# A change to a kernel

A Trainium2 kernel in raw Bass. Each change is traced through the code before it is run; then its result is given, and at the end why.

## The inputs

From the reference program:

~~~python
D_MODEL = 1024
BATCH = 1
SEQ = 1024
DEPTH = 1
BLOCK = 128
FOX_HEADS = 8
FOX_HD = 64
SWA_HEADS = 8
SWA_KV = 2
SWA_HD = 64
WINDOW = 128
POOL_WINDOWS = (2, 4, 8, 16)
POOL_GROUPS = 4
POOL_GW = 128
POOL_W = POOL_GROUPS * POOL_GW
CONV_W = 512
CONV_K = 31
N_BRANCH = 4
PEER_HEADS = 8
PEER_DQ = 256
N_KEYS = 128
N_EXPERTS = N_KEYS * N_KEYS
PEER_TOPK = 16
PEER_CHUNK = 128
LN_EPS = 1e-5
ALPHA = (2 * DEPTH) ** 0.25
BETA = (8 * DEPTH) ** -0.25
IN_SIZES = (FOX_HEADS * FOX_HD, FOX_HEADS * FOX_HD, FOX_HEADS * FOX_HD, FOX_HEADS,
            SWA_HEADS * SWA_HD, SWA_KV * SWA_HD, SWA_KV * SWA_HD,
            POOL_W, 2 * CONV_W, N_BRANCH * D_MODEL)
D_IN = 3 * FOX_HEADS * FOX_HD + FOX_HEADS + SWA_HEADS * SWA_HD + 2 * SWA_KV * SWA_HD + POOL_W + 2 * CONV_W + N_BRANCH * D_MODEL
kernel_name = "fox_pool_conv_swa_peer_deepnorm_hybrid"
_drawn_inputs = setup_inputs
def setup_inputs(seed: int = 0) -> dict:
    key = jax.random.key(seed)
    ks = jax.random.split(key, 32)
    n = lambda k, shape: jax.random.normal(k, shape, jnp.float32)
    L, D = DEPTH, D_MODEL
    return {
        "x": n(ks[0], (BATCH, SEQ, D)),
        "w_in": n(ks[1], (L, D, D_IN)) * D ** -0.5,
        "b_f": 3.0 + 0.5 * n(ks[2], (L, FOX_HEADS)),
        "swa_sinks": 0.5 * n(ks[3], (L, SWA_HEADS)),
        "pool_w": n(ks[4], (L, POOL_GROUPS, POOL_GW, POOL_GW)) * POOL_GW ** -0.5,
        "pool_scale": 1.0 + 0.1 * n(ks[5], (L, POOL_W)),
        "dw_w": n(ks[6], (L, CONV_K, CONV_W)) * CONV_K ** -0.5,
        "dw_b": 0.02 * n(ks[7], (L, CONV_W)),
        "conv_ln_g": 1.0 + 0.1 * n(ks[8], (L, CONV_W)),
        "conv_ln_b": 0.02 * n(ks[9], (L, CONV_W)),
        "p_fox": n(ks[10], (L, FOX_HEADS * FOX_HD, D)) * (FOX_HEADS * FOX_HD) ** -0.5 * BETA,
        "p_swa": n(ks[11], (L, SWA_HEADS * SWA_HD, D)) * (SWA_HEADS * SWA_HD) ** -0.5 * BETA,
        "p_pool": n(ks[12], (L, POOL_W, D)) * POOL_W ** -0.5 * BETA,
        "p_conv": n(ks[13], (L, CONV_W, D)) * CONV_W ** -0.5 * BETA,
        "w_out": n(ks[14], (L, D, D)) * D ** -0.5 * BETA,
        "ln1_g": 1.0 + 0.1 * n(ks[15], (L, D)),
        "ln1_b": 0.02 * n(ks[16], (L, D)),
        "peer_wq": n(ks[17], (L, D, PEER_HEADS * PEER_DQ)) * D ** -0.5,
        "peer_k1": n(ks[18], (L, N_KEYS, PEER_DQ // 2)) * (PEER_DQ // 2) ** -0.5,
        "peer_k2": n(ks[19], (L, N_KEYS, PEER_DQ // 2)) * (PEER_DQ // 2) ** -0.5,
        "peer_u": n(ks[20], (L, N_EXPERTS, D)) * D ** -0.5,
        "peer_v": n(ks[21], (L, N_EXPERTS, D)) * BETA,
        "ln2_g": 1.0 + 0.1 * n(ks[22], (L, D)),
        "ln2_b": 0.02 * n(ks[23], (L, D)),
    }
def setup_inputs(seed=0):
    import zlib
    import numpy as np
    out = dict(_drawn_inputs(seed))
    spreads = {}
    factors = {'swa_sinks': 3.414, 'dw_b': 3.362, 'conv_ln_b': 4.731, 'ln2_b': 2.923}
    for name, (base, spread) in spreads.items():
        noise = np.random.default_rng([zlib.crc32(name.encode()), seed]).standard_normal(out[name].shape)
        drawn = base * np.exp(spread * noise) if base else spread * noise
        out[name] = __import__('jax').numpy.asarray(drawn.astype(out[name].dtype))
    for name, factor in factors.items():
        out[name] = (out[name] * factor).astype(out[name].dtype)
    return out
~~~

## The kernel

This version passes the check below. Parts that the changes do not touch are left out, as marked.

~~~python
from contextlib import ExitStack
import concourse.bass as bass
from concourse import mybir
import numpy as np
ALU = mybir.AluOpType
ACT = mybir.ActivationFunctionType
AX = mybir.AxisListType
F32 = mybir.dt.float32
F16 = mybir.dt.float16
BF16 = mybir.dt.bfloat16
U32 = mybir.dt.uint32
P = 128
D = 1024
T = 1024
KD = D // P
NCH = T // P
H = 8
HD = 64
CK = 31
NB = 4
TOPK = 16
NKEY = 128
NSEL = H * TOPK
NEXP = NKEY * NKEY
ND = NCH // 2
CA = 2
DT = ND * P
NU = 2
NV = 8
# ... lines 30 to 32 left out
ALPHA = 2.0 ** 0.25
WS = 256.0
RWS = 1.0 / WS
# ... lines 36 to 43 left out
CW = 256
# ... lines 45 to 49 left out
def mm3(pe, out, a_hi, a_lo, b_hi, b_lo, first, last):
    pe.matmul(out, a_hi, b_hi, start=first, stop=False)
    pe.matmul(out, a_hi, b_lo, start=False, stop=False)
    return pe.matmul(out, a_lo, b_hi, start=False, stop=last)
def project(nc, ctx, M, A):
    sem = lambda n: ctx.enter_context(nc.semaphore(n))
    Tt, xhl, hc, cacc, wf, wh, wl, pa, pb, sq, rs = (
        M[n] for n in "T xhl hc cacc wf wh wl pa pb sq rs".split())
    ps = M["ps"]
# ... lines 59 to 70 left out
        sem(n) for n in "mean_mm centred squared sq_used conv_std normed silu".split())
# ... lines 72 to 75 left out
    xf = Tt[:, 0:KD, :]
# ... lines 77 to 86 left out
        for dst, src in M["const_loads"]:
# ... lines 88 to 95 left out
        def split(b, s):
            act.wait_ge(w_in[s], b * 8 + (16 - 8 * s))
            act.activation(wh[s][:], wf[s][:], ACT.Copy, scale=WS)
            act.activation(wf[s][:], wf[s][:], ACT.Copy, scale=WS).then_inc(w_scaled, 1)
# ... lines 100 to 179 left out
        def unit(s, half, by_token, first=False):
# ... lines 181 to 236 left out
        for half in range(2):
# ... lines 238 to 242 left out
    def _(dve):
# ... lines 244 to 272 left out
        for g in range(4):
# ... lines 274 to 276 left out
            for s in range(g + 1):
                src, dst = bufs[s % 2], bufs[(s + 1) % 2]
# ... lines 279 to 311 left out
def attention(nc, ctx, M, A):
    sem = lambda n: ctx.enter_context(nc.semaphore(n))
    Tt, ps = M["T"], M["ps"]
    cb, sb, pt, nb, rsum, ident = (M[n] for n in "cb sb pt nb rsum ident".split())
# ... lines 316 to 342 left out
    s_done, s_read, p_done = sem("scores"), sem("scores_read"), sem("probs")
# ... lines 344 to 348 left out
        sem(n) for n in "swa_scores swa_max swa_exp swa_den swa_pv swa_y".split())
# ... lines 350 to 358 left out
    def _(act):
# ... lines 360 to 365 left out
        def copy_group(g):
            kind = groups[g][0]
            bank = ps[:, 4 + g % 2, :]
# ... lines 369 to 425 left out
    def _(pe):
        def scores(u):
# ... lines 428 to 432 left out
            lo = r * HD
# ... lines 434 to 441 left out
        def turn(g):
            group_free(pe, g)
            kind = groups[g][0]
            bank = ps[:, 4 + g % 2, :]
# ... lines 446 to 462 left out
        def values(u):
# ... lines 464 to 492 left out
        def swa_scores(n):
            k0 = P if n == 0 else 0
            for h in range(H):
                r, j = h // 4, h % 4
                lo = r * HD
# ... lines 498 to 531 left out
    def _(dve):
# ... lines 533 to 545 left out
        def copy_group(g):
            kind = groups[g][0]
            bank = ps[:, 4 + g % 2, :]
# ... lines 549 to 612 left out
        def swa_finish(n):
            dve.wait_ge(ws_pv, n + 1)
            for r in range(2):
                ins = nc.vector.tensor_tensor(
# ... lines 617 to 640 left out
def merge_first(nc, ctx, M, A):
    sem = lambda n: ctx.enter_context(nc.semaphore(n))
    Tt, ps, xhl, sf, sh, sl, sg, tmp = (M[n] for n in "T ps xhl sf sh sl sg tmp".split())
# ... lines 644 to 687 left out
    def _(pe):
        for s in range(NS):
            pe.wait_ge(ready, s + 1)
            for c in range(HC):
                m = HC * s + c
                tok = slice(P * c, P * c + P)
                pe.wait_ge(free, m + 1)
                for k in range(KD):
                    ins = mm3(pe, ps[:, m % 4, 0:CW], xhl[:, 0, 0, k, tok], xhl[:, 0, 1, k, tok], sh[s % 2][:, k, :],
# ... lines 697 to 699 left out
                for j in range(4):
                    ins = mm3(pe, ps[:, 4 + m % 4, 0:CW], y[:, j, c, 0, :], y[:, j, c, 1, :], sh[s % 2][:, KD + j, :],
                              sl[s % 2][:, KD + j, :], j == 0, j == 3)
                ins.then_inc(y_mm, 1)
    @block.vector
    def _(dve):
        nc.vector.memset(tmp[0], 0.0).then_inc(free, 4)
        for t in range(3):
            dve.wait_ge(first_high, t + 1)
            third = slice(4 * t, 4 * t + 4)
            ins = nc.vector.scalar_tensor_tensor(sl[0][:, third, :], sf[0][:, third, :], WS, sh[0][:, third, :],
                                                 ALU.mult, ALU.subtract)
        ins.then_inc(ready, 1)
        for m in range(HC * NS):
# ... lines 714 to 720 left out
            dst = Tt[:, S_X1 + c, CW * cq:CW * cq + CW]
            dve.wait_ge(gate, m + 1)
            dve.wait_ge(y_mm, m + 1)
            nc.vector.scalar_tensor_tensor(dst if b == 0 else tmp[m % 2], ps[:, 4 + m % 4, 0:CW], RWS, sg[m % 4],
                                           ALU.mult, ALU.mult).then_inc(free, 1)
            if b:
                dve.wait_ge(free, m + 5)
                nc.vector.tensor_tensor(dst, dst, tmp[m % 2], ALU.add)
HALF = NCH // 2
SEQ = [("m", 0), ("m", 1), ("x", 0), ("x", 1)]
NA = len(SEQ)
SEQ += [("m", 2), ("m", 3), ("x", 2), ("m", 4), ("x", 3), ("m", 5), ("x", 4), ("m", 6), ("x", 5), ("m", 7), ("x", 6), ("x", 7)]
X_STEP = {c: i for i, (kind, c) in enumerate(SEQ) if kind == "x"}
# ... lines 734 to 747 stand in the diff
MERGE_ROWS = ITEM_ROW[NITEM]
D_ROWS = {X_STEP[c]: (MERGE_ROWS + DROW * (c - CA), MERGE_ROWS + DROW * (c - CA + 1)) for c in range(CA, NCH)}
ROW_TABLES = D_ROWS[X_STEP[NCH - 1]][1]
FIRST_PIECES = 70
ITEM_CHOICES = ((0, FIRST_PIECES, 0, 6), (1, 0, 12, 76))
def choice_items():
    at, turn = {}, {}
    for c, k0, a, b in ITEM_CHOICES:
        for i in range(b - a):
            lo, hi = k0 + (NT - k0) * i // (b - a), k0 + (NT - k0) * (i + 1) // (b - a)
            at[a + i] = (c, lo, hi)
            if lo <= 123 < hi:
                turn[a + i + 1] = c
    return at, turn
ITEM_PIECES, ITEM_EXP = choice_items()
ITEM_HID = next(m for m in range(NITEM) if ITEM_ROW[m] <= NSEL - 1 < ITEM_ROW[m + 1]) + 1
# ... lines 764 to 783 stand in the diff
    return slot, use, prev
CHOICE_BLOCKS = {4: (0, 12), 5: (14, 29), 6: (31, 53), 7: (55, 77), 2: (78, 95)}
def block_rows():
    rows, at = [], float(ROW_TABLES)
# ... lines 788 to 809 stand in the diff
    spans[3] = (max(ROW_VALUES, 560) + 4, max(ROW_VALUES, 560) + 70)
    for c, (a, b) in spans.items():
        for i in range(b - a):
            k0, k1 = NT * i // (b - a), NT * (i + 1) // (b - a)
            at.setdefault(a + i, []).append((c, k0, k1))
# ... lines 815 to 817 left out
CHOICE_AT, EXP_ROW = choice_rows()
EXP_AT = {c: block_of(n) for c, n in EXP_ROW.items() if n < ROW_VALUES}
HID_AT = {g: block_of(2 * NSEL * g + NSEL - 1) for g in range(1, ND) if 2 * NSEL * g + NSEL <= ROW_VALUES}
assert max(n for n, v in CHOICE_AT.items() if v[0][0] == 2) < 4 * NSEL - 8
assert max(n for n, v in CHOICE_AT.items() if v[0][0] == 3) < 6 * NSEL - 12
ONEHOT_AT = {}
for _w, _u in enumerate(WINDOW_AT):
    for _i in range(16):
        ONEHOT_AT[BLOCK_ROW[_u - 1 + _i]] = [(_w, 2 * _i), (_w, 2 * _i + 1)]
def ffn(nc, ctx, M, A, out):
    sem = lambda n: ctx.enter_context(nc.semaphore(n))
    Tt, ps, ident = M["T"], M["ps"], M["ident"]
    G, Q, X, xhl, hc, wof = (M[n] for n in "G Q X xhl hc_raw wof".split())
# ... lines 831 to 836 stand in the diff
    def key_tile(k):
        if k < 2:
            return Tt[:, 2 * k + 8:2 * k + 10, :].rearrange("p a c -> p (a c)")
        if k < 4:
            return hc[:, 2 * D * (k - 2):2 * D * (k - 2) + 2 * D]
        return xf[:, 2 * D * (k - 3):2 * D * (k - 3) + 2 * D] if k < 7 else G[:, 0:2 * D]
# ... lines 843 to 848 left out
    def row_t(i, a):
        at = DT * (2 * (i % 2) + a)
        return (xf[:, 0:2 * D] if i < NA else G[:, 2 * D:4 * D])[:, at:at + DT].bitcast(F16).rearrange(
            "p (a c) -> p a c", a=2)
    def row_t_tile(i, a, k):
        return row_t(i, a)[:, k // 4, P * (k % 4):P * (k % 4) + P]
    def stage(c):
# ... lines 856 to 865 stand in the diff
    def xin(c):
        return Tt[:, 14 + c, :] if c < CA else G[:, 6 * D:7 * D]
    split_in = [G[:, 3 * D * i:3 * D * i + 3 * D] for i in range(2)]
    strip = [ap.bitcast(F16).rearrange("p (h j c) -> p h j c", h=2, c=CW) for ap in split_in]
# ... lines 870 to 884 stand in the diff
    topj = spare[:, 256:512].bitcast(U32).rearrange("p (s e) -> p s e", s=2)
    keys_of = spare[:, 256:512].rearrange("p (s e) -> p s e", s=2)
    wq_in, x_in = ([sem(f"{n}{i}") for i in range(2)] for n in ("wqt_in", "xc_in"))
    wo_in, wo_kept, wo_back = [sem(f"wo_in{i}") for i in range(4)], sem("wo_kept"), sem("wo_back")
    ln_in, keys_in = sem("ln_in"), sem("keys_in")
    wo_high, wo_ready = sem("wo_high"), sem("wo_ready")
    fold_mm, fold_hi, fold_lo = sem("fold_mm"), sem("fold_hi"), sem("fold_lo")
    turned, t_hi, t_lo, mix, summed, normed = (sem(n) for n in "turned t_hi t_lo mix_mm summed normed".split())
    s_mm, s_out, s_stored, m_kept, m_in = (sem(n) for n in "s_mm s_out s_stored m_kept m_in".split())
    strip_in = [sem("split_in0"), sem("split_in1")]
# ... lines 895 to 910 stand in the diff
    block = ctx.enter_context(nc.Block())
    @block.sync
    def _(sp):
# ... lines 914 to 919 left out
        sp.dma_start(iota[:], A["iota"]).then_inc(ln_in, 16)
        for k in range(4, KD):
            sp.wait_ge(wo_ready, k - 3)
            sp.dma_start(wof[k % 4], A["w_o"][k]).then_inc(wo_in[k % 4], 16)
        sp.wait_ge(wo_ready, KD)
        sp.dma_start(ln, A["ln"][:, 0:2]).then_inc(ln_in, 16)
# ... lines 926 to 959 left out
        sp.wait_ge(used, LN_RING + 1)
        sp.dma_start(ln, A["ln"][:, 0:2]).then_inc(ln_in, 16)
        for k in range(KD):
            sp.dma_start(key_tile(k), A["folded"][k]).then_inc(m_in, 16)
        for i, (kind, c) in enumerate(SEQ[NA:]):
# ... lines 965 to 969 left out
        sp.wait_ge(s_stored, 16 * (NCH - 1))
# ... lines 971 to 973 left out
        def weights_store(w):
            sp.wait_ge(w_out, 32 * w + 32)
            for a in range(4):
                sp.dma_start(A["weights"][32 * a:32 * a + 32, :, P * w:P * w + P].rearrange("b e t -> e b t"),
                             wst[a // 2][:, 32 * (a % 2):32 * (a % 2) + 32, :]).then_inc(w_st, 16)
# ... lines 979 to 983 left out
        weights_store(1)
        choice_load(6)
# ... lines 986 to 1005 stand in the diff
            sp.dma_start(out[P * c:P * c + P, :], x1[c]).then_inc(stored, 16)
        sp.wait_ge(stored, 16 * ND)
        sp.wait_ge(sparse_stored, 16 * ND)
    @block.gpsimd
    def _(pool):
        def finished(g):
# ... lines 1012 to 1019 stand in the diff
            if r == 0:
                pool.wait_ge(chosen, g + 1)
            if R_PREV[n] >= 0:
                pool.wait_ge(used, R_PREV[n] + 1)
            e = r % NSEL
            nc.gpsimd.indirect_dma_start(
                ring[R_SLOT[n]], None, A["u" if r < NSEL else "v"],
                bass.IndirectOffsetOnAxis(ap=idx[:, g, e:e + 1], axis=0)).then_inc(landed[R_USE[n][0]], 16)
# ... lines 1028 to 1038 left out
    def _(pe):
        def turn(i):
            kind, c = SEQ[i]
# ... lines 1042 to 1091 left out
        def steps(first, last, end):
            for i in range(first, last):
                if i + 1 < end:
                    turn(i + 1)
                kind, c = SEQ[i]
# ... lines 1097 to 1106 left out
        for m in range(NITEM):
            s, cc = divmod(m, CB)
            c = CA + cc
            tok = slice(P * (c % 2), P * (c % 2) + P)
            if cc == 0:
                pe.wait_ge(strip_in[s % 2], 16 * (s // 2 + 1))
            if m >= 4:
                pe.wait_ge(product_done, m - 3)
            hi, lo = strip[s % 2][:, 0], strip[s % 2][:, 1]
            for k in range(KD):
                ins = mm3(pe, ps[:, m % 4, 0:CW], xhl[:, c // 2, 0, k, tok], xhl[:, c // 2, 1, k, tok], hi[:, k, :],
                          lo[:, k, :], k == 0, k == KD - 1)
            ins.then_inc(gate_mm, 1)
            y = yT[s % NB]
            for j in range(4):
                ins = mm3(pe, ps[:, 4 + m % 4, 0:CW], y[:, j, c, 0, :], y[:, j, c, 1, :], hi[:, KD + j, :],
                          lo[:, KD + j, :], j == 0, j == 3)
            ins.then_inc(y_mm, 1)
        pe.wait_ge(product_done, NITEM - 2)
        turn(NA)
# ... lines 1127 to 1146 stand in the diff
            if w:
                pe.wait_ge(tri_out, w)
            for f in range(3):
                m = pe.transpose(ps[:, 0, P * f:P * f + P], pick[:, w % 2, f, :], ident[:])
            m.then_inc(tri_mm, 1)
        def weight_group(w, q):
            n = 32 * w + q
            pe.wait_ge(a_done, n + 1)
            if n >= 3:
# ... lines 1156 to 1163 stand in the diff
                if u == at - 1:
                    turn_picks(w)
                if at <= u < at + 16:
                    for q in range(2 * (u - at), 2 * (u - at) + 2):
                        weight_group(w, q)
            table_block(u)
        pe.wait_ge(w_out, 32 * ND)
# ... lines 1171 to 1182 stand in the diff
        def high(i):
            act.wait_ge(turned, i + 1)
            if i >= 2:
                kind, c = SEQ[i - 2]
                act.wait_ge(*((mix, c + 1) if kind == "m" else (s_mm, 4 * c + 4)))
            act.activation(row_t(i, 0), ps[:, 0:2, :], ACT.Copy).then_inc(t_hi, 1)
        def exps(k):
            act.wait_ge(exp_in, k + 1)
            act.activation(gx[:], gx[:], ACT.Exp).then_inc(exp_out, 1)
        def steps(first, last, end):
            for i in range(first, last):
# ... lines 1194 to 1199 stand in the diff
                        if c > CA and q == 0:
                            act.wait_ge(s_stored, 16 * (c - 1))
                        act.activation(stage(c)[:, 2 * q:2 * q + 2, :], ps[:, 6 + q % 2, :].rearrange(
                            "p (a b) -> p a b", a=2), ACT.Copy, scale=RWS).then_inc(s_out, 1)
        def hid_out(g):
            act.wait_ge(used, 2 * NSEL * g + NSEL)
            act.activation(hid[:, g % 2, :], hid[:, g % 2, :], ACT.Gelu).then_inc(hid_gelu, 1)
        high(0)
        for k in range(KD):
            if k >= 4:
                act.wait_ge(wo_in[k % 4], 16)
            act.activation(wo(0, k, 0), wof[k % 4], ACT.Copy, scale=WS).then_inc(wo_high, 1)
# ... lines 1212 to 1214 left out
        for b in range(2 * H):
            col = slice(P * b, P * b + P)
            for a in range(2):
                u = 2 * b + a
                act.wait_ge(fold_mm, u + 1)
                src = ps[:, 4 + (u + 2) % 4, :].rearrange("p (j n) -> p j n", j=4)
                act.activation(first_keys[a][:, :, 0, col], src, ACT.Copy, scale=WS).then_inc(fold_hi, 1)
        steps(CA, NA, NA)
        for m in range(NITEM):
# ... lines 1224 to 1226 left out
            act.activation(sg[m % 4], ps[:, m % 4, 0:CW], ACT.Sigmoid, scale=RWS).then_inc(gate, 1)
            if m in ITEM_EXP:
                exps(CHOICES.index(ITEM_EXP[m]))
            if m == ITEM_HID:
                hid_out(0)
# ... lines 1232 to 1265 stand in the diff
            act.wait_ge(w_mm, n + 1)
            if q == 0:
                act.wait_ge(used, OLD_RING + 1)
# ... lines 1269 to 1280 stand in the diff
                    for q in range(2):
                        gated(w, q)
                if at <= u < at + 16:
                    for q in range(2 * (u - at), 2 * (u - at) + 2):
                        weights_out(w, q)
# ... lines 1286 to 1311 stand in the diff
        def layer_norm(row):
            gain, shift = ln[:, 0, :], ln[:, 1, :]
# ... lines 1314 to 1332 left out
        def low(i):
            dve.wait_ge(t_hi, i + 1)
            nc.vector.tensor_tensor(row_t(i, 1), ps[:, 0:2, :], row_t(i, 0), ALU.subtract).then_inc(t_lo, 1)
        def with_input(c):
# ... lines 1337 to 1339 left out
            dve.wait_ge(mix, c + 1)
            nc.vector.scalar_tensor_tensor(x1[c], ps[:, 2 + 2 * (c % 2):4 + 2 * (c % 2), :].rearrange("p a b -> p (a b)"),
                                           RWS, xin(c), ALU.mult, ALU.add).then_inc(summed, 1)
# ... lines 1343 to 1346 left out
        def choose(c, k):
# ... lines 1348 to 1442 left out
            elif k in (129, 132):
                s = (k - 129) // 3
                ins = nc.vector.tensor_reduce(keys_of[:, s, :], oh, AX.X, ALU.add)
                if s:
                    ins.then_inc(sc_free, 1)
                dve.drain()
            elif k == 133:
                ka, kb = keys_of[:, 0, :], keys_of[:, 1, :]
                if c >= HALF:
                    d = c - HALF
                    if d >= 2:
                        dve.wait_ge(tri_mm, d - 1)
# ... lines 1455 to 1463 left out
            elif k == 135:
                dst = pick[:, c % 2, 2, :] if c >= HALF else gg[:, c % 2, :]
                nc.vector.tensor_tensor(dst.rearrange("p (h k) -> p h k", h=H), gx[:].rearrange("p (h k) -> p h k", h=H),
                                        gsum[:].rearrange("p (h o) -> p h o", o=1).to_broadcast([P, H, TOPK]),
                                        ALU.mult).then_inc(picked if c >= HALF else chosen, 1)
                dve.drain()
# ... lines 1470 to 1492 stand in the diff
        def row(n):
            g, r = divmod(n, 2 * NSEL)
            e = r % NSEL
            for w, q in ONEHOT_AT.get(n, ()):
                onehots(w, q)
            for c, a, b in CHOICE_AT.get(n, ()):
# ... lines 1499 to 1505 stand in the diff
                dve.drain()
            src = ring[R_SLOT[n]]
            dve.wait_ge(landed[R_USE[n][0]], 16 * R_USE[n][1])
            if r < NSEL:
                nc.vector.tensor_tensor_reduce(src, src, x1[g], 1.0, 0.0, ALU.mult, ALU.add,
                                               hid[:, g % 2, e:e + 1]).then_inc(used, 1)
            elif e < 2:
                nc.vector.tensor_scalar(acc[e], src, hid[:, g % 2, e:e + 1], None, ALU.mult).then_inc(used, 1)
            else:
                dve.wait_ge(used, n - 1)
                nc.vector.scalar_tensor_tensor(acc[e % 2], src, hid[:, g % 2, e:e + 1], acc[e % 2], ALU.mult, ALU.add
                                               ).then_inc(used, 1)
# ... lines 1518 to 1527 left out
        def merge_item(m):
            s, cc = divmod(m, CB)
            cq, b = divmod(s, NB)
            dst = x1[CA + cc][:, CW * cq:CW * cq + CW]
# ... lines 1532 to 1536 left out
            if b:
                dve.wait_ge(product_done, m + 1)
                ins = nc.vector.tensor_tensor(dst, dst, tmp[m % 2], ALU.add)
                if s == NSTRIP - 1:
                    ins.then_inc(merged, 1)
        def steps(first, last, end):
            for i in range(first, last):
                kind, c = SEQ[i]
# ... lines 1545 to 1562 left out
        for b in range(2 * H):
# ... lines 1564 to 1566 left out
            for a in range(2):
                u = 2 * b + a
                dve.wait_ge(fold_hi, u + 1)
                src = ps[:, 4 + (u + 2) % 4, :].rearrange("p (j n) -> p j n", j=4)
                nc.vector.scalar_tensor_tensor(first_keys[a][:, :, 1, col], src, WS, first_keys[a][:, :, 0, col], ALU.mult,
                                               ALU.subtract).then_inc(fold_lo, 1)
        steps(CA, NA, NA)
        for m in range(NITEM):
            merge_item(m)
            c, k0, k1 = ITEM_PIECES.get(m, (0, 0, 0))
# ... lines 1577 to 1579 left out
                row(n)
        low(NA)
# ... lines 1582 to 1594 stand in the diff
def build_mix(nc, ctx, A, out):
    keep = lambda n, s, d: ctx.enter_context(nc.sbuf_tensor(n, s, d))
    M = {}
    M["T"] = keep("tiles", [P, NSLOT, T], F32)
    M["ps"] = ctx.enter_context(nc.psum_tensor("ps", [P, 8, 512], F32))
    M["ident"] = keep("ident", [P, P], F32)
    M["eps"] = keep("eps", [P, 1], F32)
    Tt = M["T"]
# ... lines 1603 to 1607 left out
    A = dict(A)
# ... lines 1609 to 1611 left out
        A[n] = nc.dram_tensor(n + "_kept", shape, F32, kind="Internal").ap()
    A["v_blocks"] = A["v"].rearrange("(b e) c -> b e c", e=P)
    with ExitStack() as early:
        sb = lambda n, s, d: early.enter_context(nc.sbuf_tensor(n, s, d))
# ... lines 1616 to 1669 left out
        G = M["G"] = sb("shared_32k", [P, 8 * D], F32)
        Q = M["Q"] = sb("scores_and_norm", [P, 4 * D], F32)
        X = M["X"] = sb("x_row", [P, D], F32)
# ... lines 1673 to 1676 left out
        M["sf"] = [ap.rearrange("p (j c) -> p j c", c=CW) for ap in (
            Tt[:, 16:19, :].rearrange("p a c -> p (a c)"), Q[:, 0:3 * D])]
        M["sg"] = [G[:, 6 * D + CW * i:6 * D + CW * i + CW] for i in range(4)]
        M["tmp"] = [G[:, 7 * D + CW * i:7 * D + CW * i + CW] for i in range(2)]
        with ExitStack() as c3:
            merge_first(nc, c3, M, A)
        for n, name, shape, dt in (
                ("iota", "iota_sb", [P, NKEY], F32),
# ... lines 1685 to 1691 stand in the diff
                ("posf", "place_parts_f", [P, 4, NSEL], F32),
                ("gx", "exponents", [P, NSEL], F32),
                ("gsum", "gate_sum", [P, H], F32)):
            M[n] = sb(name, shape, dt)
        M["kt"] = M["pick"][:, 0, 0:2, :]
        ffn(nc, early, M, A, out)
def layout(x, w_in, b_f, swa_sinks, pool_w, pool_scale, dw_w, dw_b, conv_ln_g, conv_ln_b,
# ... lines 1699 to 1708 left out
    wt = np.concatenate([cols[n] for n in "ca cg po qs qf kf ks vf vs".split()], 1)
# ... lines 1710 to 1757 left out
    A = {n: nc.dram_tensor(n, a.shape, mybir.dt.from_np(a.dtype), kind="ExternalInput").ap()
         for n, a in arrays.items()}
# ... lines 1760 to 1764 left out
~~~

## The check

Each version is built for the chip and then run in the instruction-level simulator with its race detector on. The run must end, and the outputs must be finite and agree with the reference within bounds. A version can fail by a data race, a semaphore race, a deadlock, NaN or inf, wrong values, a read of memory that it has not written, or a refusal by the build. The simulator fills memory that was never written with NaN and refuses most reads of bytes that still belong to an earlier tile.

## Change 1, to the kernel above

~~~diff
--- before.py
+++ after.py
@@ -734,14 +734,13 @@
 NSTRIP = NQ * NB
 CB = NCH - CA
 NITEM = NSTRIP * CB
-GS = 4096.0
 ROOT_GUESS = float(0x5F3759DF)
 NROW = 2 * ND * NSEL
 CHOICES = [0, 1, 4, 5, 6, 7, 2, 3]
 NT = 136
 WINDOW_AT = [14, 38, 63, 88]
 NBLK = NEXP // P
-NV, NUT = 6, 4
+NV, NUT, NP = 6, 3, 4
 DROW = 13
 ROWS_FROM = 8
 ITEM_ROW = [5 * max(m - ROWS_FROM, 0) // 3 for m in range(NITEM + 1)]
@@ -764,20 +763,21 @@
 RING_SWITCH = ROW_TABLES + 16
 def ring_tables(values):
     last = {s: -1 for s in range(5)}
-    slot, use, prev, count = [], [], [], {s: 0 for s in range(11)}
+    slot, use, prev, count = [], [], [], {s: 0 for s in range(10)}
     for n in range(NROW):
         if n == MERGE_ROWS - 8:
             del last[3], last[4]
         if n == MERGE_ROWS + 4:
             last[5] = MERGE_ROWS
         if n == RING_SWITCH:
-            last = {2: last[2], **{s: ROW_TABLES + s - 5 for s in range(6, 11)}}
+            last = {2: last[2], **{s: ROW_TABLES + s - 5 for s in range(6, 10)}}
         if n == values + 16:
-            last.update({s: values + s - 6 for s in range(11, 14)})
+            del last[9]
+            last.update({s: values + s - 6 for s in range(10, 14)})
         s = min(last, key=lambda k: (last[k], k))
         prev.append(last[s])
         last[s] = n
-        i = s if s < 11 else (0, 1, 5)[s - 11]
+        i = s if s < 10 else (0, 1, 5, 3)[s - 10]
         count[i] += 1
         slot.append(s)
         use.append((i, count[i]))
@@ -788,22 +788,27 @@
     for u in range(NBLK):
         rows.append(int(at))
         pairs = any(w - 1 <= u < w + 15 for w in WINDOW_AT)
-        left = 8.8 if any(w <= u < w + 16 for w in WINDOW_AT) else 7.1
+        left = 7.4 if any(w <= u < w + 16 for w in WINDOW_AT) else 6.0
         left -= 2.8 if pairs else 0.0
         left -= sum(0.36 * NT / (b - a) for a, b in CHOICE_BLOCKS.values() if a <= u < b)
         at += max(left, 1.0) / ROW_US
     return rows + [int(at)]
-ROW_US = 1.4
+ROW_US = 1.5
 BLOCK_ROW = block_rows()
 ROW_VALUES = BLOCK_ROW[NBLK]
 R_SLOT, R_USE, R_PREV = ring_tables(ROW_VALUES)
 OLD_RING = max(n for n in range(NROW) if R_SLOT[n] in (0, 1, 5))
+Q_RING = max(n for n in range(NROW) if R_SLOT[n] == 9)
 LN_RING = max(n for n in range(NROW) if R_SLOT[n] in (3, 4))
 def block_of(n):
     return max(u for u in range(NBLK) if BLOCK_ROW[u] <= n)
-PRODUCT_AT = {}
+PRODUCT_ROW = [ROW_VALUES + 2 + (NROW - 26 - ROW_VALUES) * j // NBLK for j in range(NBLK)]
+PRODUCT_AT, LOW_AT = {}, {}
 for _j in range(NBLK):
-    PRODUCT_AT.setdefault(ROW_VALUES + 2 + (NROW - 26 - ROW_VALUES) * _j // NBLK, []).append(_j)
+    PRODUCT_AT.setdefault(PRODUCT_ROW[_j], []).append(_j)
+for _u in range(NBLK):
+    LOW_AT.setdefault(ROW_TABLES + _u if _u < 3 else max(BLOCK_ROW[_u] + 1, ROW_TABLES + 3), []).append(("u", _u))
+    LOW_AT.setdefault(PRODUCT_ROW[_u] + 4, []).append(("v", _u))
 def choice_rows():
     at, turn = {}, {}
     spans = {c: (BLOCK_ROW[a], BLOCK_ROW[b]) for c, (a, b) in CHOICE_BLOCKS.items()}
@@ -831,6 +836,8 @@
     xf = xhl[:].rearrange("p s h k t -> p (s h k t)").bitcast(F32)
     sco, ln = Q[:, 0:2 * D], Q[:, 2 * D:4 * D].rearrange("p (a c) -> p a c", a=2)
     acc = [Tt[:, 20 + a, :] for a in range(2)]
+    def pair(ap):
+        return ap.bitcast(F16).rearrange("p (h n) -> p h n", h=2)
     def pairs(ap):
         return ap.bitcast(F16).rearrange("p (k h n) -> p k h n", h=2, n=2 * D)
     first_keys = [pairs(G[:]), pairs(Tt[:, 14:22, :].rearrange("p a c -> p (a c)"))]
@@ -856,10 +863,12 @@
         flat = sco if c == 0 else Q[:, 2 * D:4 * D] if c < CA else G[:, 4 * D:6 * D]
         return flat.rearrange("p (k n) -> p k n", k=KD)
     wst = [ap.rearrange("p (i t) -> p i t", t=P) for ap in (xf, G[:])]
-    vt = [xf[:, D * j:D * j + D] for j in range(NV)]
-    wt = [xf[:, D * NV + DT * j:D * NV + DT * j + DT] for j in range(4)]
+    vt = [xf[:, D * j:D * j + D] for j in range(NP)]
+    vp = [pair(xf[:, D * (NP + j):D * (NP + j) + D]) for j in range(NP)]
+    wp = [pair(Tt[:, 4 + j // 2, DT * (j % 2):DT * (j % 2) + DT]) for j in range(NP)]
     gt, ht = ([G[:, DT * (j + o):DT * (j + o) + DT] for j in range(NV)] for o in (0, NV))
-    hout = [Q[:, 2 * D + DT * i:2 * D + DT * i + DT] for i in range(4)]
+    hout = [Q[:, 2 * D + DT * i:2 * D + DT * i + DT] for i in range(2)]
+    wtf = [G[:, 6 * D + DT * i:6 * D + DT * i + DT] for i in range(2)]
     sc = sco.rearrange("p (b n) -> p b n", n=NKEY)
     oh = sco.rearrange("p (e a) -> p e a", a=16)
     wqt = [Q[:, D * i:D * i + D] for i in range(2)]
@@ -870,15 +879,17 @@
     sg = [G[:, 6 * D + CW * i:6 * D + CW * i + CW] for i in range(4)]
     tmp = [G[:, 7 * D + CW * i:7 * D + CW * i + CW] for i in range(2)]
     yT = [M[n] for n in ("yT_fox", "yT_pool", "yT_conv", "yT_swa")]
-    x1t = Tt[:, 0:4, :].rearrange("p a (b t) -> p (a b) t", b=2)
-    ut = [Tt[:, 4 + i, :].rearrange("p (k e) -> p k e", k=KD) for i in range(NUT)]
-    o2, ah, o1 = (Tt[:, i, :].bitcast(F16).rearrange("p (s t n) -> p s t n", s=4, t=4) for i in (8, 9, 10))
-    ring = ([xf[:, 0:D], xf[:, D:2 * D], X[:], Q[:, 2 * D:3 * D], Q[:, 3 * D:4 * D], G[:, 7 * D:8 * D], Tt[:, 11, :]]
-            + [hc[:, D * i:D * i + D] for i in range(4)] + [Tt[:, i, :] for i in (8, 9, 10)])
+    x1p = Tt[:, 0:4, :].rearrange("p a c -> p (a c)").bitcast(F16).rearrange("p (h k t) -> p h k t", h=2, k=KD)
+    ut = [Tt[:, 4 + i, :] for i in range(NUT)]
+    up = [pair(ap) for ap in (Tt[:, 7, :], Tt[:, 11, :], hc[:, 3 * D:4 * D])]
+    onehot_space = Tt[:, 8:11, :].rearrange("p a c -> p (a c)").rearrange("p (f s t n) -> p f s t n", f=2, s=3, t=4)
+    o2, o1 = onehot_space[:, 0], onehot_space[:, 1]
+    ring = ([xf[:, 0:D], xf[:, D:2 * D], X[:], Q[:, 2 * D:3 * D], Q[:, 3 * D:4 * D], G[:, 7 * D:8 * D]]
+            + [hc[:, D * i:D * i + D] for i in range(3)] + [Q[:, 3 * D:4 * D]] + [Tt[:, i, :] for i in (8, 9, 10, 11)])
     x1 = [Tt[:, S_X1 + c, :] for c in range(NCH)]
     kt, iota, cand, v16, ix, top, pos, posf = (
         M[n] for n in "kt iota cand v16 ix top pos posf".split())
-    idx, gg, hid, pick, pt, gh16 = (M[n] for n in "idx_all gg_all hid_all pick pick_t gh16".split())
+    idx, gg, hid, pick, pt = (M[n] for n in "idx_all gg_all hid_all pick pick_t".split())
     gx, gsum = M["gx"], M["gsum"]
     spare = cand[:].rearrange("p h n -> p (h n)")
     ixf = spare[:, 0:256].rearrange("p (b a) -> p b a", a=16)
@@ -895,16 +906,17 @@
     gate_mm, y_mm, gate, product_done, merged = (sem(n) for n in "gate_mm y_mm gate product_done merged".split())
     sc_in, sc_free, exp_in, exp_out = (sem(n) for n in "sc_in sc_free exp_in exp_out".split())
     chosen, picked = sem("chosen"), sem("picked")
-    landed = [sem(f"landed{i}") for i in range(11)]
+    landed = [sem(f"landed{i}") for i in range(10)]
     used = sem("rows_used")
     hid_gelu = sem("hid_gelu")
-    dense_mm, dense_out = sem("dense_turned"), sem("dense_x1t")
+    dense_mm, dense_hi, dense_lo = sem("dense_turned"), sem("dense_hi"), sem("dense_lo")
     u_in = [sem(f"u_in{i}") for i in range(NUT)]
-    h_mm, h_out = sem("h_mm"), sem("h_out")
-    h_st = [sem(f"h_stored{i}") for i in range(4)]
-    tri_mm, tri_hi, tri_out, tri_lo = (sem(n) for n in "tri_mm tri_hi tri_out tri_lo".split())
+    u_hi, u_lo, h_mm, h_out = sem("u_hi"), sem("u_lo"), sem("h_mm"), sem("h_out")
+    h_st = [sem(f"h_stored{i}") for i in range(2)]
+    tri_mm, tri_out = sem("tri_mm"), sem("tri_out")
     o_done, a_done, w_mm, w_out, w_st = (sem(n) for n in "onehots gated w_mm w_out w_stored".split())
-    v_in = [sem(f"v_in{i}") for i in range(NV)]
+    v_in, hw_in = [sem(f"v_in{i}") for i in range(NP)], [sem(f"hw_in{i}") for i in range(NV)]
+    v_hi, v_lo, p_hi, p_lo = (sem(n) for n in "v_hi v_lo p_hi p_lo".split())
     sc_late, sparse_stored = sem("sc_late"), sem("sparse_stored")
     p_done, v_used = sem("products"), sem("v_used")
     sparse_done, dense_done, stored = (sem(n) for n in "sparse_done dense_done stored".split())
@@ -986,20 +998,22 @@
         weights_store(2)
         weights_store(3)
         def value_block(j):
-            s = j % NV
-            sp.dma_start(vt[s], A["v_blocks"][j]).then_inc(v_in[s], 16)
-            sp.wait_ge(h_st[j % 4], 16 * (j // 4 + 1))
-            sp.dma_start(ht[s], A["h"][j]).then_inc(v_in[s], 16)
-            sp.dma_start(gt[s], A["weights"][j]).then_inc(v_in[s], 16)
+            if j >= NP:
+                sp.wait_ge(v_lo, j - NP + 1)
+            sp.dma_start(vt[j % NP], A["v_blocks"][j]).then_inc(v_in[j % NP], 16)
+            if j >= NV:
+                sp.wait_ge(p_done, j - NV + 1)
+            sp.wait_ge(h_st[j % 2], 16 * (j // 2 + 1))
+            sp.dma_start(ht[j % NV], A["h"][j]).then_inc(hw_in[j % NV], 16)
+            sp.dma_start(gt[j % NV], A["weights"][j]).then_inc(hw_in[j % NV], 16)
         sp.wait_ge(w_st, 64 * ND)
-        for j in range(NV):
+        for j in range(NBLK):
             value_block(j)
-        for i in range(4):
-            sp.wait_ge(h_st[i], 16 * (NBLK // 4))
-        sp.dma_start(ln, A["ln"][:, 2:4]).then_inc(ln_in, 16)
-        for j in range(NV, NBLK):
-            sp.wait_ge(v_used, j - NV + 1)
-            value_block(j)
+            if j == 12:
+                sp.wait_ge(used, Q_RING + 1)
+                for i in range(2):
+                    sp.wait_ge(h_st[i], 8 * NBLK)
+                sp.dma_start(ln, A["ln"][:, 2:4]).then_inc(ln_in, 16)
         for d in range(ND):
             sp.wait_ge(dense_done, d + 1)
             c = HALF + d
@@ -1012,8 +1026,21 @@
             c = g
             pool.wait_ge(sparse_done, g + 1)
             pool.dma_start(out[P * c:P * c + P, :], x1[c]).then_inc(sparse_stored, 16)
+        def low_part(kind, j):
+            if kind == "u":
+                pool.wait_ge(u_hi, j + 1)
+                if j >= 3:
+                    pool.wait_ge(h_mm, j - 2)
+                nc.gpsimd.scalar_tensor_tensor(up[j % 3][:, 1, :], ut[j % NUT], WS, up[j % 3][:, 0, :], ALU.mult,
+                                               ALU.subtract).then_inc(u_lo, 1)
+            else:
+                pool.wait_ge(v_hi, j + 1)
+                nc.gpsimd.scalar_tensor_tensor(vp[j % NP][:, 1, :], vt[j % NP], WS, vp[j % NP][:, 0, :], ALU.mult,
+                                               ALU.subtract).then_inc(v_lo, 1)
         for n in range(NROW):
             g, r = divmod(n, 2 * NSEL)
+            for kind, j in LOW_AT.get(n, ()):
+                low_part(kind, j)
             if n == 0:
                 pool.wait_ge(s_mm, 4 * CA)
                 pool.wait_ge(s_stored, 16 * (CA - 1))
@@ -1127,20 +1154,21 @@
         steps(NA, len(SEQ), len(SEQ))
         for d in range(ND):
             if d >= 2:
-                pe.wait_ge(dense_out, d - 1)
+                pe.wait_ge(dense_lo, d - 1)
             for k in range(KD):
                 m = pe.transpose(ps[:, 2 + 2 * (d % 2) + k // 4, P * (k % 4):P * (k % 4) + P],
                                  x1[HALF + d][:, P * k:P * k + P], ident[:])
             m.then_inc(dense_mm, 1)
-        pe.wait_ge(dense_out, ND)
+        pe.wait_ge(dense_lo, ND)
         pe.wait_ge(s_out, 4 * NCH)
         def table_block(u):
-            pe.wait_ge(u_in[u % NUT], 16 * (u // NUT + 1))
+            pe.wait_ge(u_lo, u + 1)
             if u >= 4:
                 pe.wait_ge(h_out, u - 3)
-            bank = 4 + u % 4
+            hi, lo = (up[u % 3][:, a, :].rearrange("p (k e) -> p k e", k=KD) for a in range(2))
             for k in range(KD):
-                m = pe.matmul(ps[:, bank, :], ut[u % NUT][:, k, :], x1t[:, k, :], start=k == 0, stop=k == KD - 1)
+                m = mm3(pe, ps[:, 4 + u % 4, :], hi[:, k, :], lo[:, k, :], x1p[:, 0, k, :], x1p[:, 1, k, :], k == 0,
+                        k == KD - 1)
             m.then_inc(h_mm, 1)
         def turn_picks(w):
             pe.wait_ge(picked, w + 1)
@@ -1156,8 +1184,7 @@
                 pe.wait_ge(w_out, n - 2)
             for t in range(4):
                 dst = ps[:, 1 + n % 3, P * t:P * t + P]
-                pe.matmul(dst, o2[:, n % 4, t, :], ah[:, n % 4, t, :], start=True, stop=False)
-                m = pe.matmul(dst, o2[:, n % 4, t, :], o1[:, n % 4, t, :], start=False, stop=True)
+                m = pe.matmul(dst, o2[:, n % 3, t, :], o1[:, n % 3, t, :], start=True, stop=True)
             m.then_inc(w_mm, 1)
         for u in range(NBLK):
             for w, at in enumerate(WINDOW_AT):
@@ -1171,12 +1198,15 @@
         pe.wait_ge(tri_out, ND)
         pe.wait_ge(h_out, NBLK)
         for j in range(NBLK):
-            pe.wait_ge(v_in[j % NV], 48 * (j // NV + 1))
-            pe.wait_ge(p_done, j + 1)
+            pe.wait_ge(v_lo, j + 1)
+            pe.wait_ge(p_lo, j + 1)
             for t in range(ND):
-                for half in range(2):
-                    m = pe.matmul(ps[:, 2 * t + half, :], wt[j % 4][:, P * t:P * t + P],
-                                  vt[j % NV][:, DT * half:DT * half + DT], start=j == 0, stop=j == NBLK - 1)
+                tok = slice(P * t, P * t + P)
+                for a, b in ((0, 0), (0, 1), (1, 0)):
+                    for half in range(2):
+                        m = pe.matmul(ps[:, 2 * t + half, :], wp[j % NP][:, a, tok],
+                                      vp[j % NP][:, b, DT * half:DT * half + DT], start=j == a == b == 0,
+                                      stop=j == NBLK - 1 and a == 1)
             m.then_inc(v_used, 1)
     @block.scalar
     def _(act):
@@ -1194,6 +1224,10 @@
                 kind, c = SEQ[i]
                 if i + 1 < end:
                     high(i + 1)
+                if i == X_STEP[NCH - 2]:
+                    act.wait_ge(mix, NCH)
+                    for u in range(NUT):
+                        act.dma_start(ut[u], A["u_t"][u]).then_inc(u_in[u], 16)
                 if kind == "x":
                     for q in range(4):
                         act.wait_ge(s_mm, 4 * c + q + 1)
@@ -1232,34 +1266,31 @@
         act.wait_ge(product_done, NITEM)
         high(NA)
         steps(NA, len(SEQ), len(SEQ))
-        for i in range(NUT):
-            act.dma_start(ut[i], A["u_t"][i]).then_inc(u_in[i], 16)
+        def table_high(u):
+            act.wait_ge(u_in[u % NUT], 16 * (u // NUT + 1))
+            if u >= 3:
+                act.wait_ge(h_mm, u - 2)
+            act.activation(up[u % 3][:, 0, :], ut[u % NUT], ACT.Copy, scale=WS).then_inc(u_hi, 1)
+        table_high(0)
         for d in range(ND):
             act.wait_ge(dense_mm, d + 1)
-            act.activation(x1t[:, :, P * d:P * d + P],
+            act.activation(x1p[:, 0, :, P * d:P * d + P],
                            ps[:, 2 + 2 * (d % 2):4 + 2 * (d % 2), :].rearrange("p a (k c) -> p (a k) c", c=P), ACT.Copy
-                           ).then_inc(dense_out, 1)
+                           ).then_inc(dense_hi, 1)
+        table_high(1)
         def pick_copies(w):
             act.wait_ge(tri_mm, w + 1)
             if w:
                 act.wait_ge(w_mm, 32 * w)
                 act.wait_ge(o_done, 32 * w)
-            act.activation(pt[:, 0:2, :].rearrange("p a b -> p (a b)"), ps[:, 0, 0:2 * P], ACT.Copy).then_inc(tri_hi, 1)
-            act.activation(gh16[:], ps[:, 0, 2 * P:3 * P], ACT.Copy, scale=GS)
-            act.activation(pt[:, 2, :], ps[:, 0, 2 * P:3 * P], ACT.Copy, scale=GS).then_inc(tri_hi, 1)
-            act.wait_ge(tri_hi, 2 * w + 2)
-            act.activation(pt[:, 3, :], gh16[:], ACT.Copy).then_inc(tri_out, 1)
-            act.wait_ge(tri_lo, w + 1)
+            act.activation(pt[:].rearrange("p a b -> p (a b)"), ps[:, 0, 0:3 * P], ACT.Copy).then_inc(tri_out, 1)
             act.wait_ge(tri_out, w + 1)
         def gated(w, q):
             n = 32 * w + q
             act.wait_ge(o_done, n + 1)
-            if n >= 4:
-                act.wait_ge(w_mm, n - 3)
             for t in range(4):
                 tok = slice(4 * q + t, 4 * q + t + 1)
-                act.activation(ah[:, n % 4, t, :], o1[:, n % 4, t, :], ACT.Copy, scale=pt[:, 3, tok])
-                ins = act.activation(o1[:, n % 4, t, :], o1[:, n % 4, t, :], ACT.Copy, scale=pt[:, 2, tok])
+                ins = act.activation(o1[:, n % 3, t, :], o1[:, n % 3, t, :], ACT.Copy, scale=pt[:, 2, tok])
             ins.then_inc(a_done, 1)
         def weights_out(w, q):
             n = 32 * w + q
@@ -1269,12 +1300,16 @@
                 if w:
                     act.wait_ge(w_st, 64 * w)
             src = ps[:, 1 + n % 3, :].rearrange("p (t i) -> p i t", t=4)
-            act.activation(wst[0][:, :, 4 * q:4 * q + 4], src[:, 0:64, :], ACT.Copy, scale=1.0 / GS)
-            act.activation(wst[1][:, :, 4 * q:4 * q + 4], src[:, 64:128, :], ACT.Copy, scale=1.0 / GS).then_inc(w_out, 1)
+            act.activation(wst[0][:, :, 4 * q:4 * q + 4], src[:, 0:64, :], ACT.Copy)
+            act.activation(wst[1][:, :, 4 * q:4 * q + 4], src[:, 64:128, :], ACT.Copy).then_inc(w_out, 1)
         def next_table(u):
-            if u + NUT < NEXP // P:
+            if u + NUT < NBLK:
+                act.wait_ge(u_lo, u + 1)
                 act.dma_start(ut[u % NUT], A["u_t"][u + NUT]).then_inc(u_in[u % NUT], 16)
+            if u + 2 < NBLK:
+                table_high(u + 2)
         for u in range(NBLK):
+            next_table(u)
             for w, at in enumerate(WINDOW_AT):
                 if u == at - 1:
                     pick_copies(w)
@@ -1286,26 +1321,36 @@
                     for q in range(2 * (u - at) + 2, min(2 * (u - at) + 4, 32)):
                         gated(w, q)
             act.wait_ge(h_mm, u + 1)
-            if u >= 4:
-                act.wait_ge(h_st[u % 4], 16 * (u // 4))
-            act.activation(hout[u % 4], ps[:, 4 + u % 4, :], ACT.Gelu).then_inc(h_out, 1)
-            next_table(u)
+            if u >= 2:
+                act.wait_ge(h_st[u % 2], 16 * (u // 2))
+            act.activation(hout[u % 2], ps[:, 4 + u % 4, :], ACT.Gelu, scale=RWS).then_inc(h_out, 1)
             act.wait_ge(h_out, u + 1)
-            act.dma_start(A["h"][u], hout[u % 4]).then_inc(h_st[u % 4], 16)
+            act.dma_start(A["h"][u], hout[u % 2]).then_inc(h_st[u % 2], 16)
             for c, at in EXP_AT.items():
                 if at == u:
                     exps(CHOICES.index(c))
             for g, at in HID_AT.items():
                 if at == u:
                     hid_out(g)
-        for g in range(1 + len(HID_AT), ND):
-            if EXP_ROW[3] < 2 * NSEL * g + NSEL:
-                break
-            hid_out(g)
-        exps(7)
-        for g in range(1 + len(HID_AT), ND):
-            if EXP_ROW[3] < 2 * NSEL * g + NSEL:
-                hid_out(g)
+        def value_high(j):
+            act.wait_ge(v_in[j % NP], 16 * (j // NP + 1))
+            if j >= NP:
+                act.wait_ge(v_used, j - NP + 1)
+            act.activation(vp[j % NP][:, 0, :], vt[j % NP], ACT.Copy, scale=WS).then_inc(v_hi, 1)
+        def product_high(j):
+            act.wait_ge(p_done, j + 1)
+            act.activation(wp[j % NP][:, 0, :], wtf[j % 2], ACT.Copy).then_inc(p_hi, 1)
+        for j in range(2):
+            value_high(j)
+        for n in range(ROW_VALUES, NROW):
+            if n == EXP_ROW[3]:
+                exps(7)
+            for j in PRODUCT_AT.get(n, ()):
+                product_high(j)
+                if j + 2 < NBLK:
+                    value_high(j + 2)
+            if n % (2 * NSEL) == NSEL - 1:
+                hid_out(n // (2 * NSEL))
     @block.vector
     def _(dve):
         st, mv, rs = M["st"], M["mv"], M["rstd"]
@@ -1470,23 +1515,24 @@
         def onehots(w, q):
             n = 32 * w + q
             if q == 0:
-                dve.wait_ge(tri_hi, 2 * w + 2)
-                nc.vector.tensor_tensor(pt[:, 2, :], pt[:, 2, :], gh16[:], ALU.subtract).then_inc(tri_lo, 1)
-            if n >= 4:
-                dve.wait_ge(w_mm, n - 3)
+                dve.wait_ge(tri_out, w + 1)
+            if n >= 3:
+                dve.wait_ge(w_mm, n - 2)
             keys = iota[:].rearrange("p (o n) -> p o n", o=1).to_broadcast([P, 4, NKEY])
             for f, dst in ((1, o2), (0, o1)):
                 ins = nc.vector.tensor_tensor(
-                    dst[:, n % 4, :, :],
+                    dst[:, n % 3, :, :],
                     pt[:, f, 4 * q:4 * q + 4].rearrange("p (t o) -> p t o", o=1).to_broadcast([P, 4, NKEY]), keys,
                     ALU.is_equal)
             ins.then_inc(o_done, 1)
         def product(j):
-            s = j % NV
-            dve.wait_ge(v_in[s], 48 * (j // NV + 1))
-            if j >= 4:
-                dve.wait_ge(v_used, j - 3)
-            nc.vector.tensor_tensor(wt[j % 4], gt[s], ht[s], ALU.mult).then_inc(p_done, 1)
+            dve.wait_ge(hw_in[j % NV], 32 * (j // NV + 1))
+            if j >= 2:
+                dve.wait_ge(p_hi, j - 1)
+            nc.vector.scalar_tensor_tensor(wtf[j % 2], gt[j % NV], WS, ht[j % NV], ALU.mult, ALU.mult).then_inc(p_done, 1)
+        def product_low(j):
+            dve.wait_ge(p_hi, j + 1)
+            nc.vector.tensor_tensor(wp[j % NP][:, 1, :], wtf[j % 2], wp[j % NP][:, 0, :], ALU.subtract).then_inc(p_lo, 1)
         def second_norm(g):
             dve.wait_ge(ln_in, 64)
             layer_norm(x1[g]).then_inc(sparse_done, 1)
@@ -1499,7 +1545,11 @@
                 for k in range(a, b):
                     choose(c, k)
             for j in PRODUCT_AT.get(n, ()):
+                if j:
+                    product_low(j - 1)
                 product(j)
+            if n == PRODUCT_ROW[NBLK - 1] + 3:
+                product_low(NBLK - 1)
             if r == NSEL:
                 dve.wait_ge(hid_gelu, g + 1)
                 nc.vector.tensor_tensor(hid[:, g % 2, :], hid[:, g % 2, :], gg[:, g % 2, :], ALU.mult)
@@ -1582,13 +1632,20 @@
         steps(NA, len(SEQ), len(SEQ))
         dve.wait_ge(s_mm, 4 * NCH)
         dve.wait_ge(s_stored, 16 * (NCH - 1))
-        dve.wait_ge(dense_mm, ND)
+        for d in range(ND):
+            dve.wait_ge(dense_hi, d + 1)
+            nc.vector.tensor_tensor(x1p[:, 1, :, P * d:P * d + P],
+                                    ps[:, 2 + 2 * (d % 2):4 + 2 * (d % 2), :].rearrange("p a (k c) -> p (a k) c", c=P),
+                                    x1p[:, 0, :, P * d:P * d + P], ALU.subtract).then_inc(dense_lo, 1)
         for n in range(ROW_TABLES, NROW):
             row(n)
+        for d in range(ND):
+            nc.vector.tensor_scalar(x1[HALF + d], x1[HALF + d], ALPHA, None, ALU.mult)
+        dve.drain()
         dve.wait_ge(v_used, NBLK)
         for d in range(ND):
             dst = x1[HALF + d]
-            nc.vector.scalar_tensor_tensor(dst, dst, ALPHA, ps[:, 2 * d:2 * d + 2, :].rearrange("p a b -> p (a b)"),
+            nc.vector.scalar_tensor_tensor(dst, ps[:, 2 * d:2 * d + 2, :].rearrange("p a b -> p (a b)"), RWS * RWS, dst,
                                            ALU.mult, ALU.add)
             dve.drain()
             layer_norm(dst).then_inc(dense_done, 1)
@@ -1685,7 +1742,7 @@
                 ("st", "bn_st", [P, 2, 6], F32), ("mv", "bn_mv", [P, 2], F32), ("rstd", "rstd", [P, 3], F32),
                 ("idx_all", "expert_ids", [P, ND, NSEL], U32), ("gg_all", "gates", [P, 2, NSEL], F32),
                 ("hid_all", "hidden_sums", [P, 2, NSEL], F32), ("pick", "picks", [P, 2, 3, NSEL], F32),
-                ("pick_t", "picks_t", [P, 4, P], F32), ("gh16", "gate_hi", [P, P], F16),
+                ("pick_t", "picks_t", [P, 3, P], F32),
                 ("cand", "key_sums", [P, H, 80], F32), ("v16", "best_keys", [P, 2 * H, 16], F32),
                 ("ix", "best_key_ids", [P, 2 * H, 16], U32),
                 ("top", "best_sums", [P, H, 16], F32), ("pos", "best_places", [P, H, 16], U32),
~~~

### Trace

1. The diff, in order.
- Constants: `GS` goes; `NUT` 4→3; `NP = 4` is new.
- `ring_tables`: 10 landing semaphores; slot 9 is dropped at `values + 16`, and slots 10..13 appear.
- `block_rows`: `left` is 7.4/6.0 instead of 8.8/7.1, `ROW_US` 1.5 instead of 1.4. `PRODUCT_ROW`, `LOW_AT` and `Q_RING` are new.
- Views: `x1p` (Tt 0:4), `ut` (Tt 4..6), `up` (Tt 7, Tt 11, hc 3D:4D), fp32 one-hots in Tt 8:11 with three slots, `vt`/`vp` in xf, `wp` in Tt 4..5, `wtf` in G 6D:7D, `hout` two deep.
- Semaphores: `dense_hi/lo`, `u_hi/lo`, `v_hi/lo`, `p_hi/lo`, `hw_in`; `tri_hi/lo` go.
- SP: value loads reordered. Pool: `low_part`. PE: three-term products and, in each weight group, one product per `t` instead of two. Act: early `ut` loads, `table_high`, `value_high`, `product_high`. DVE: `dense_lo`, one-hots with period 3, `product_low`, a new tail.
- Allocation: `pick_t` shrinks, `gh16` goes.

2. Do the views fit? The one-hots take 2·3·4·128 = 3072 fp32, exactly Tt 8:11. `vt` is xf 0:4D and `vp` xf 4D:8D; `gt`/`ht` fill G 0:6D, `wtf` G 6D:7D, and G 7D: stays with ring slot 5. `hout` is Q 2D:3D, beside slot 9 at Q 3D:4D. SBUF allocation falls. Among the views named in this step, nothing overlaps by arithmetic.

3. Early `ut` loads: at i = 14 `act.wait_ge(mix, NCH)` holds them until m7 (i = 13) is mixed. PE finishes m7 before turning step 15, so the wait can be met. The lines placing `wo` in Tt are left out; if these slots hold only `wo`, mix = 8 covers them.

4. `up` and `x1p`: `table_high(0)` follows `steps(...)`, whose last x step waits `s_mm` 32, so key tiles in Tt 8:12 and hc are finished. For u = 3, act waits `h_mm` 1 before overwriting `up[0]`; the reload of `ut[0]` with block 3 waits `u_lo` 1. DVE's residual reads banks 2..5 after `dense_hi` and PE overwrites them after `dense_lo` d-1. These uses are ordered.

5. Do `wp` or slot 13 (Tt 11) trample live table tiles? Act reaches `product_high(0)` only after `h_mm` 128, which needs `u_lo` 128. DVE's `product_low(0)` waits `p_hi` 1 at `PRODUCT_ROW[1]`, about values+5; slot 13 needs `used` of values+8. By then PE has read `up[1]`. That closes it.

6. The schedule constants. `block_rows` starts at an integer. NITEM = 16·6 = 96, `MERGE_ROWS` = 5·88//3 = 146, and `ROW_TABLES` = 146 + 6·13 = 224. A choice costs 0.36·136 = 48.96.
- u = 0..11: 6.0 − 48.96/12 = 1.92, or 1.28 rows each: at = 239.36 at u = 12.
- u = 12: 6.0/1.5 = 4, giving 243.36 at u = 13.
- u = 13: `pairs` is true and u is not yet in the 7.4 range: 3.2/1.5 = 2.133, giving 245.493 at u = 14.
- u = 14..28: 7.4 − 2.8 − 48.96/15 = 1.336, or 0.8907 rows each.

Thus the positions are 15: 246.38, 16: 247.27, 17: 248.17, 18: 249.06, 19: 249.95, 20: 250.84, 21: 251.73, 22: 252.62, 23: 253.51, 24: 254.40, 25: 255.29, 26: 256.18, 27: 257.07, 28: 257.96. Blocks 18 and 19 both map to row 249; blocks 27 and 28 both map to row 257. Under the old numbers this step was (8.8 − 2.8 − 3.264)/1.4 = 1.95 rows, so these rows were distinct.

7. Who relies on distinct rows? `ONEHOT_AT[BLOCK_ROW[_u - 1 + _i]] = [(_w, 2 * _i), (_w, 2 * _i + 1)]` assigns and does not append. For window 0, `_u` = 14: index 5 (block 18) stores q = 10, 11 at row 249, then index 6 (block 19) replaces them with q = 12, 13. Index 14 (block 27) stores 28, 29 at row 257, and index 15 (block 28) replaces them with 30, 31. `row(n)` is the printed caller of `onehots`, so q = 10, 11, 28 and 29 of window 0 are never built. `LOW_AT` and `PRODUCT_AT` use `setdefault(...).append`, so they lose nothing.

8. Does that stop the machine? Each `onehots` gives one `o_done`. At row 249, `onehots(0, 12)` waits `w_mm` 10, which groups 0..9 supply; it raises `o_done` to 11. `gated(0, 10)` waits exactly 11 and passes, scaling slot 1, which still holds group 7. Then `onehots(0, 13)` waits `w_mm` 11, met by group 10; `o_done` is 12. The count runs two behind from here, and each later one-hot n needs only `w_mm` n−2, hence `o_done` n−2, which n−2 calls have supplied. The machine keeps moving up to q = 27, where `o_done` = 26.

9. Row 257: the next call is `onehots(0, 30)`. It waits `w_mm` 28, meaning weight group 27 is done. That group waits `a_done` 28; `gated(0, 27)` waits `o_done` 28. Only 26 have been given, and the 27th would come from the instruction DVE is holding back. DVE waits on PE, PE on act, act on DVE. No other printed line increments `o_done`. DVE executes in order, so no later row can break the cycle.

10. Could the hang be avoided by an earlier order? Even without the `w_mm` wait, window 0 would deliver 28 increments against 32 needed, and the next `onehots` waits `tri_out` 2, which act gives only after window 0's gates. The conclusion stands twice.

11. Does period 3 alone jam? Normally row BLOCK_ROW[v] needs group 2i−2 in PE iteration v, whose predecessor `table_block(v-1)` needs Pool's low part at row BLOCK_ROW[v-1]+1. Pool reaches that before DVE uses the row, since its ring waits trail by several rows. That part is sound.

12. Is something met before row 257? In the three-slot reuse, `gated(0, 10)` follows `onehots(0, 12)`, which had already waited for group 9, so group 7's reads of slot 1 are over; no race appears. `tensor_tensor` `is_equal` into fp32 SBUF and the Pool `scalar_tensor_tensor` on SBUF touch no PSUM. The assert on choice 2 (below 504) holds: about 1.1 rows per block in its span ends well under it. SP's value waits come later.

13. Weighing: the mis-scaled groups 10 and 11 would give wrong values, but the run never reaches an output to compare. The cycle at row 257 follows from constants and is independent of timing, so a deadlock is expected first. A race hidden in left-out lines is the lesser alternative.

Verdict before the run: it deadlocks (chance of passing: 3 in 100).

### Result

The version was refused by the build.

~~~text
ValueError: I-9727: Engine Pool is invalid for TensorScalarPtr instruction. Must be DVE. A scalar_tensor_tensor runs only on the Vector engine (DVE), and the compiler refuses the program. Use nc.vector.scalar_tensor_tensor
  line 1754, in build_mix: ffn(nc, early, M, A, out)
  line 1023, in ffn: @block.gpsimd
  line 1043, in _: low_part(kind, j)
  line 1034, in low_part: nc.gpsimd.scalar_tensor_tensor(up[j % 3][:, 1, :], ut[j % NUT], WS, up[j % 3][:, 0, :], ALU.mult,
~~~

## Why change 1 failed

Another version passed the same check. Against the failing version (the hunks that bear on the fault; 2 others are left out):

~~~diff
--- before.py
+++ after.py
@@ -828,7 +828,7 @@
 ONEHOT_AT = {}
 for _w, _u in enumerate(WINDOW_AT):
     for _i in range(16):
-        ONEHOT_AT[BLOCK_ROW[_u - 1 + _i]] = [(_w, 2 * _i), (_w, 2 * _i + 1)]
+        ONEHOT_AT.setdefault(BLOCK_ROW[_u - 1 + _i], []).extend([(_w, 2 * _i), (_w, 2 * _i + 1)])
 def ffn(nc, ctx, M, A, out):
     sem = lambda n: ctx.enter_context(nc.semaphore(n))
     Tt, ps, ident = M["T"], M["ps"], M["ident"]
@@ -1031,12 +1032,10 @@
                 pool.wait_ge(u_hi, j + 1)
                 if j >= 3:
                     pool.wait_ge(h_mm, j - 2)
-                nc.gpsimd.scalar_tensor_tensor(up[j % 3][:, 1, :], ut[j % NUT], WS, up[j % 3][:, 0, :], ALU.mult,
-                                               ALU.subtract).then_inc(u_lo, 1)
+                nc.gpsimd.tensor_tensor(up[j % 3][:, 1, :], ut[j % NUT], up[j % 3][:, 0, :], ALU.subtract).then_inc(u_lo, 1)
             else:
                 pool.wait_ge(v_hi, j + 1)
-                nc.gpsimd.scalar_tensor_tensor(vp[j % NP][:, 1, :], vt[j % NP], WS, vp[j % NP][:, 0, :], ALU.mult,
-                                               ALU.subtract).then_inc(v_lo, 1)
+                nc.gpsimd.tensor_tensor(vp[j % NP][:, 1, :], vt[j % NP], vp[j % NP][:, 0, :], ALU.subtract).then_inc(v_lo, 1)
         for n in range(NROW):
             g, r = divmod(n, 2 * NSEL)
             for kind, j in LOW_AT.get(n, ()):
@@ -1270,7 +1269,8 @@
             act.wait_ge(u_in[u % NUT], 16 * (u // NUT + 1))
             if u >= 3:
                 act.wait_ge(h_mm, u - 2)
-            act.activation(up[u % 3][:, 0, :], ut[u % NUT], ACT.Copy, scale=WS).then_inc(u_hi, 1)
+            act.activation(up[u % 3][:, 0, :], ut[u % NUT], ACT.Copy, scale=WS)
+            act.activation(ut[u % NUT], ut[u % NUT], ACT.Copy, scale=WS).then_inc(u_hi, 1)
         table_high(0)
         for d in range(ND):
             act.wait_ge(dense_mm, d + 1)
@@ -1333,10 +1333,11 @@
                 if at == u:
                     hid_out(g)
         def value_high(j):
-            act.wait_ge(v_in[j % NP], 16 * (j // NP + 1))
+            act.wait_ge(v_in[j % NP], 16 + 16 * (j // NP + 1))
             if j >= NP:
                 act.wait_ge(v_used, j - NP + 1)
-            act.activation(vp[j % NP][:, 0, :], vt[j % NP], ACT.Copy, scale=WS).then_inc(v_hi, 1)
+            act.activation(vp[j % NP][:, 0, :], vt[j % NP], ACT.Copy, scale=WS)
+            act.activation(vt[j % NP], vt[j % NP], ACT.Copy, scale=WS).then_inc(v_hi, 1)
         def product_high(j):
             act.wait_ge(p_done, j + 1)
             act.activation(wp[j % NP][:, 0, :], wtf[j % 2], ACT.Copy).then_inc(p_hi, 1)
~~~

The rule comes from the message: a `scalar_tensor_tensor` "runs only on the Vector engine (DVE)". The change adds `low_part` inside the Pool block, and both branches call `nc.gpsimd.scalar_tensor_tensor`.

`LOW_AT` schedules ("u", 0) at row `ROW_TABLES`, so the Pool loop reaches `low_part(kind, j)` while the program is being built. The message names the `up[j % 3][:, 1, :]` line. The `vp[j % NP][:, 1, :]` call would be refused by the same rule, but the build never got that far (not run). Counts, slots and row numbers play no part.

The repair is a real cure. Pool now issues `tensor_tensor` with `ALU.subtract`. The GPSIMD page describes `tensor_tensor` on that engine, with an add as its example, and the passing build accepts the subtract. The multiply by `WS` moves to the scalar engine: `act.activation(ut[u % NUT], ut[u % NUT], ACT.Copy, scale=WS)`, and likewise for `vt[j % NP]`. `u_hi` and `v_hi` are now incremented by that second activation, so Pool reads the scaled table. Scaling by 256 is exact here, so the residual is the same. The other `scalar_tensor_tensor` calls printed in the kernel stand under `nc.vector`.

On a chip. The build refuses this version, so no program exists and nothing reaches a chip.

The trace in hindsight. Step 12 went wrong. It took "the Pool `scalar_tensor_tensor` on SBUF" as legal because it touches no PSUM. That tests the memory and leaves open whether Pool has the instruction. Every printed `scalar_tensor_tensor` in the kernel before the change is an `nc.vector` call, and the new `nc.gpsimd.scalar_tensor_tensor` was the first on another engine, which called for a check of its own. Step 13 then ranked a runtime cycle first, although a build refusal comes before any run.

Step 9 stops the scalar engine one group late: with `o_done` at 26, `gated(0, 26)` already waits for 27. The cycle it argues is unaffected.

Step 12 also misstates the pace in the span of choice 2. By `block_rows`, about 1.15 rows per block holds only for blocks 88 to 94; block 78 takes 3.01, blocks 79 to 86 take 2.08 each and block 87 takes 0.67. The span runs from row 359 to row 388, so the assert still holds.

The second fault, the overwritten `ONEHOT_AT` entries at rows 249 and 257, recounts correctly from `block_rows`. The passing version does not have it: `setdefault(...).extend(...)` keeps both pairs. The deadlock itself was not run.

To carry over. When a change puts an operation on an engine that has not issued it before in the kernel, check that the engine has that instruction before judging operands or tracing schedules. For `scalar_tensor_tensor` the message allows only the Vector engine.
